# A change to a kernel

A Trainium2 kernel in raw Bass for eight cores. Each change is traced through the code before it is run; then its result is given, and at the end why.

## The inputs

From the reference program:

~~~python
D_MODEL = 1024
BATCH = 8
SEQ = 4096
DEPTH = 1
DA_HEADS = 4
DA_HEAD_DIM = 64
DA_V_DIM = 2 * DA_HEAD_DIM
DA_WIDTH = DA_HEADS * DA_V_DIM
QK_WIDTH = DA_HEADS * 2 * DA_HEAD_DIM
FT_GROUPS = 4
FT_GROUP_DIM = 128
FT_WIDTH = FT_GROUPS * FT_GROUP_DIM
MIX_WIDTH = DA_WIDTH + FT_WIDTH
IN_PROJ_WIDTH = 2 * QK_WIDTH + DA_WIDTH + FT_WIDTH
D_FF = 2816
CONV_WIDTH = 3
Q_BLOCK = 128
EPS = 1e-6
SUBLN_EPS = 1e-5
def setup_inputs(seed: int = 0) -> dict:
    key = jax.random.key(seed)
    ks = jax.random.split(key, 16)
    f32 = jnp.float32
    nrm = lambda k, shape, s: (jax.random.normal(k, shape, f32) * s)
    return {
        "x": jax.random.normal(ks[0], (BATCH, SEQ, D_MODEL), f32),
        "g_mix": 1.0 + nrm(ks[1], (DEPTH, D_MODEL), 0.02),
        "w_in": nrm(ks[2], (DEPTH, D_MODEL, IN_PROJ_WIDTH), D_MODEL ** -0.5),
        "lambda_q1": nrm(ks[3], (DEPTH, DA_HEAD_DIM), 0.1),
        "lambda_k1": nrm(ks[4], (DEPTH, DA_HEAD_DIM), 0.1),
        "lambda_q2": nrm(ks[5], (DEPTH, DA_HEAD_DIM), 0.1),
        "lambda_k2": nrm(ks[6], (DEPTH, DA_HEAD_DIM), 0.1),
        "g_subln": 1.0 + nrm(ks[7], (DEPTH, DA_V_DIM), 0.02),
        "w_ft": nrm(ks[8], (DEPTH, FT_GROUPS, FT_GROUP_DIM, FT_GROUP_DIM), FT_GROUP_DIM ** -0.5),
        "w_out": nrm(ks[9], (DEPTH, MIX_WIDTH, D_MODEL), MIX_WIDTH ** -0.5),
        "g_ffn": 1.0 + nrm(ks[10], (DEPTH, D_MODEL), 0.02),
        "w_up": nrm(ks[11], (DEPTH, D_MODEL, 2 * D_FF), D_MODEL ** -0.5),
        "w_conv": nrm(ks[12], (DEPTH, CONV_WIDTH, 2 * D_FF), CONV_WIDTH ** -0.5),
        "b_conv": nrm(ks[13], (DEPTH, 2 * D_FF), 0.01),
        "w_down": nrm(ks[14], (DEPTH, D_FF, D_MODEL), D_FF ** -0.5),
        "g_final": 1.0 + nrm(ks[15], (D_MODEL,), 0.02),
    }
~~~

## The kernel

This version passes the check below. Parts that the changes do not touch are left out, as marked.

~~~python
import math
from contextlib import ExitStack
import numpy as np
import concourse.bass as bass
import concourse.mybir as mybir
from concourse.bass_utils import run_bass_kernel_spmd
F32 = mybir.dt.float32
BF16 = mybir.dt.bfloat16
F16 = mybir.dt.float16
I32 = mybir.dt.int32
AF = mybir.ActivationFunctionType
ALU = mybir.AluOpType
AX = mybir.AxisListType
S_LEN = 4096
D = 1024
NT = S_LEN // 128
KC = D // 128
NH = 4
DFF = 2816
NCH = DFF // 128
EPS = 1e-6
SUBLN_EPS = 1e-5
LAMBDA_INIT = 0.8 - 0.6 * math.exp(0.0)
SLOPES = [2.0 ** (-8.0 * (h + 1) / NH) for h in range(NH)]
PI_IN = 3.1415925
FT_NORM = 1.0 / math.sqrt(4096.0 * 128.0)
def build_program():
# ... lines 28 to 30 left out
    x_d = dr("x", [S_LEN, D])
# ... lines 32 to 36 left out
    wout_d = dr("w_out", [D, D])
    gffn_d = dr("g_ffn", [D])
# ... lines 39 to 41 left out
    wdn_d = dr("w_down", [DFF, D])
    gfin_d = dr("g_final", [D])
    y_d = dr("y", [S_LEN, D], F32, "ExternalOutput")
    wup_s = nc.dram_tensor("wup_s", [NCH, 128, 2 * KC * 128], BF16).ap()
    y_s = nc.dram_tensor("y_s", [64, 128, 512], BF16).ap()
    with ExitStack() as st:
        def sb(name, shape, dt, stack=st):
            return stack.enter_context(nc.sbuf_tensor(name, shape, dt))
        def sem(name):
            return st.enter_context(nc.semaphore(name))
        mixT = sb("mixT", [128, 8, S_LEN], BF16)
        ident = sb("ident", [128, 128], BF16)
        gsub = sb("gsub", [128, 128], F32)
        wcv = sb("wcv", [128, 4, 2 * NCH], F32)
        lams = sb("lams", [128, 8], F32)
        nbias = sb("nbias", [128, 1], F32)
        pt = st.enter_context(nc.psum_tensor("pt", [128, 1024], BF16))
        pa = st.enter_context(nc.psum_tensor("pa", [128, 1024], F32))
        pb = st.enter_context(nc.psum_tensor("pb", [128, 1024], F32))
        pc = st.enter_context(nc.psum_tensor("pc", [128, 1536], F32))
# ... lines 62 to 65 left out
        with ExitStack() as phab:
            QT = sb("QT", [128, NH, S_LEN], BF16, phab)
            KT = sb("KT", [128, NH, S_LEN], BF16, phab)
            VA = sb("VA", [128, NT, NH, 129], BF16, phab)
            with ExitStack() as ph:
                NX = 3
# ... lines 72 to 79 left out
                s_x = [sem("a_x%d" % i) for i in range(NX)]
# ... lines 81 to 83 left out
                s_sq, s_var, s_ln, s_rstd, s_xn = sem("a_sq"), sem("a_var"), sem("a_ln"), sem("a_rstd"), sem("a_xn")
                s_tr, s_hT, s_proj, s_v = sem("a_tr"), sem("a_hT"), sem("a_proj"), sem("a_v")
# ... lines 86 to 94 left out
                def a_sync(e):
                    def load_x(t):
                        if t >= NX:
                            e.wait_ge(s_xn, t - NX + 1)
                        e.dma_start(out=xt[t % NX][:], in_=x_d[t * 128:(t + 1) * 128, :]).then_inc(s_x[t % NX], 16)
# ... lines 100 to 120 left out
                def a_tensor(e):
                    e.wait_ge(s_ident, 1)
                    for sp in range(NSP + 1):
                        for tt in range(4):
                            t = sp * 4 + tt
                            if sp < NSP:
# ... lines 127 to 129 left out
                                for kc in range(KC):
                                    ins = e.transpose(pt[:, kc * 128:(kc + 1) * 128], xn[t % 2][:, kc * 128:(kc + 1) * 128], ident[:])
                                ins.then_inc(s_tr, 1)
                            if sp > 0:
                                hs = (sp - 1) % 2
                                for oi in range(tt * 3, tt * 3 + 3):
# ... lines 136 to 144 left out
                                    for kc in range(KC):
                                        ins = e.matmul(pc[:, bank * 512:(bank + 1) * 512], lhsT=win_sb[:, kc, col0:col0 + 128], rhs=hT[hs][:, kc, :], start=(kc == 0), stop=(kc == KC - 1))
                                    ins.then_inc(s_proj, 1)
                            if sp < NSP:
# ... lines 149 to 154 left out
                                for kc in range(KC):
                                    ins = e.matmul(pv[:, 0:512], lhsT=hT[sp % 2][:, kc, tt * 128:(tt + 1) * 128], rhs=win_sb[:, kc, 1024:1536], start=(kc == 0), stop=(kc == KC - 1))
                                ins.then_inc(s_v, 1)
                def a_scalar(e):
# ... lines 159 to 169 left out
                    for sp in range(NSP + 1):
                        for tt in range(4):
# ... lines 172 to 179 left out
                            if sp > 0:
                                for oi in range(tt * 3, tt * 3 + 3):
                                    n = (sp - 1) * 12 + oi
                                    if on_scalar(oi):
                                        e.wait_ge(s_proj, n + 1)
                                        dst = (QT, KT)[oi // 4]
# ... lines 186 to 188 left out
                def a_vector(e):
# ... lines 190 to 202 left out
                    for sp in range(NSP + 1):
                        for tt in range(4):
# ... lines 205 to 207 left out
                            if sp > 0:
                                for oi in range(tt * 3, tt * 3 + 3):
                                    n = (sp - 1) * 12 + oi
                                    if not on_scalar(oi):
                                        e.wait_ge(s_proj, n + 1)
                                        src = pc[:, n % 3 * 512:(n % 3 + 1) * 512]
                                        cols = slice((sp - 1) * 512, sp * 512)
                                        dst = QT[:, oi % 4, cols] if oi < 4 else KT[:, oi % 4, cols] if oi < 8 else mixT[:, 4 + oi % 4, cols]
# ... lines 216 to 236 left out
            with ExitStack() as ph:
# ... lines 238 to 261 left out
                s_ot, s_ss, s_var, s_ln, s_rstd = sem("b_ot"), sem("b_ss"), sem("b_var"), sem("b_ln"), sem("b_rstd")
                s_on, s_tr, s_mix = sem("b_on"), sem("b_tr"), sem("b_mix")
# ... lines 264 to 290 left out
                def b_tensor(e):
                    def qk(si):
# ... lines 293 to 298 left out
                        for c in range(2):
                            ins = e.matmul(ps[:, c * 512:(c + 1) * 512], lhsT=KT[c * 64:(c + 1) * 64, h, kt * 128:(kt + 1) * 128], rhs=QT[c * 64:(c + 1) * 64, h, r * 512:(r + 1) * 512], start=True, stop=not inr)
                        if inr:
                            e.wait_ge(s_Bt, 4 * (h + 1))
                            for c in range(2):
                                ins = e.matmul(ps[:, c * 512:(c + 1) * 512], lhsT=ident16[:], rhs=Bt[:, a, :], start=False, stop=True)
                        ins.then_inc(s_qk, 1)
                    def av(si):
# ... lines 307 to 310 left out
                        for c in range(2):
                            for j in range(4):
# ... lines 313 to 315 left out
                                ins = e.matmul(acc_ap(idx), lhsT=Eb[:, si % 3, c, j * 128:(j + 1) * 128], rhs=VA[:, kt, h, :], start=(opens and idx % 3 == 0), stop=(closes(r, kt) and idx in (2, 5, 7)))
# ... lines 317 to 319 left out
                    def turn(m):
                        e.wait_ge(s_on, 4 * (m + 1))
                        if m >= 1:
                            e.wait_ge(s_mix, m)
                        for j in range(4):
                            ins = e.transpose(pt[:, j * 128:(j + 1) * 128], on_t[:, j, :], ident[:])
                        ins.then_inc(s_tr, 1)
# ... lines 327 to 335 left out
                def b_scalar(e):
                    e.wait_ge(s_tabD, 3)
                    for h in range(NH):
                        for q in range(2):
                            ins = e.activation(out=fpm[:, h, q, :], in_=R2f[:], func=AF.Exp, scale=SLOPES[h] * (1 if q == 0 else -1))
                    ins.then_inc(s_fpm, 1)
                    e.wait_ge(s_tabD, 3 + 3 * NH)
                    def rstd(m):
# ... lines 344 to 346 left out
                        e.activation(out=ssb[:], in_=ssb[:], func=AF.Exp, scale=-0.5).then_inc(s_rstd, 1)
                    for si, (n, h, r, kt) in enumerate(steps):
                        a = kt - 4 * r
                        ps = pa if si % 2 == 0 else pb
# ... lines 351 to 353 left out
                        e.activation(out=Eb[:, si % 3, :, :].rearrange("p c n -> p (c n)"), in_=ps[:, 0:1024], func=AF.Exp, bias=colb[:, h, a + 28:a + 29], scale=0.125).then_inc(s_exp, 1)
# ... lines 355 to 357 left out
                def b_vector(e):
# ... lines 359 to 361 left out
                    e.tensor_copy(out=ident16[:], in_=ident[:]).then_inc(s_tabD, 1)
                    for h in range(NH):
                        e.tensor_scalar(out=colb[:, h, 0:28], in0=Rcol[:, 0:28], scalar1=SLOPES[h], scalar2=None, op0=ALU.mult).then_inc(s_tabD, 1)
                        e.tensor_scalar(out=colb[:, h, 32:60], in0=Rcol[:, 32:60], scalar1=-SLOPES[h], scalar2=None, op0=ALU.mult).then_inc(s_tabD, 1)
                        e.memset(colb[:, h, 28:32], 0.0).then_inc(s_tabD, 1)
                    e.wait_ge(s_tabD, 1)
                    def bias_tables(h):
                        for a in range(4):
# ... lines 370 to 375 left out
                            e.scalar_tensor_tensor(out=Tf[:], in0=Tf[:], scalar=-1.0, in1=Tf[:], op0=ALU.mult, op1=ALU.max).then_inc(s_Tf, 1)
                            e.wait_ge(s_Tf, 4 * k + 2)
                            e.tensor_tensor(out=Tf[:], in0=Tf[:], in1=Qr[:], op=ALU.add).then_inc(s_Tf, 1)
                            e.wait_ge(s_Tf, 4 * k + 3)
                            e.tensor_scalar(out=Tf[:], in0=Tf[:], scalar1=-8.0 * SLOPES[h], scalar2=None, op0=ALU.mult).then_inc(s_Tf, 1)
# ... lines 381 to 385 left out
                    for _, r in blocks:
                        num_before.append(num_before[-1] + (16 if r > 0 else 8))
                    def combine(m):
                        h, r = blocks[m]
                        for idx in range(8):
                            e.tensor_scalar(out=num[:, idx, :], in0=oul(0, idx), scalar1=fpm[:, h, 0, idx % 4:idx % 4 + 1], scalar2=None, op0=ALU.mult).then_inc(s_num, 1)
                        if r > 0:
                            for idx in range(8):
                                e.wait_ge(s_num, num_before[m] + idx + 1)
                                e.scalar_tensor_tensor(out=num[:, idx, :], in0=oul(1, idx), scalar=fpm[:, h, 1, idx % 4:idx % 4 + 1], in1=num[:, idx, :], op0=ALU.mult, op1=ALU.add).then_inc(s_num, 1)
# ... lines 396 to 398 left out
                        for idx in range(8):
                            e.tensor_scalar(out=Pn[:, idx, :], in0=num[:, idx, 0:128], scalar1=rden[:, idx:idx + 1], scalar2=None, op0=ALU.mult).then_inc(s_nrm, 1)
                        e.wait_ge(s_nrm, 9 * (m + 1))
                        e.scalar_tensor_tensor(out=o_t[:], in0=Pn[:, 4:8, :], scalar=lams[:, 4:5], in1=Pn[:, 0:4, :], op0=ALU.mult, op1=ALU.add).then_inc(s_ot, 1)
                        e.wait_ge(s_ot, m + 1)
                        for j in range(4):
                            e.scalar_tensor_tensor(out=junkB[:, j, :], in0=o_t[:, j, :], scalar=1.0, in1=o_t[:, j, :], op0=ALU.mult, op1=ALU.mult, accum_out=ssb[:, j:j + 1]).then_inc(s_ss, 1)
                        e.wait_ge(s_ss, 4 * (m + 1))
                        e.tensor_scalar(out=ssb[:], in0=ssb[:], scalar1=1.0 / 128, scalar2=SUBLN_EPS, op0=ALU.mult, op1=ALU.add).then_inc(s_var, 1)
                    def normalize(m):
                        h, r = blocks[m]
                        e.wait_ge(s_rstd, m + 1)
                        if m >= 1:
                            e.wait_ge(s_tr, m)
                        for j in range(4):
                            e.scalar_tensor_tensor(out=on_t[:, j, :], in0=o_t[:, j, :], scalar=ssb[:, j:j + 1], in1=gsub[:], op0=ALU.mult, op1=ALU.mult).then_inc(s_on, 1)
                        e.wait_ge(s_tr, m + 1)
                        e.tensor_copy(out=mixT[:, h, r * 512:(r + 1) * 512], in_=pt[:, 0:512]).then_inc(s_mix, 1)
                    bias_tables(0)
                    e.wait_ge(s_fpm, 1)
                    for si, (n, h, r, kt) in enumerate(steps):
                        if si + 2 < len(steps) and h + 1 < NH and si + 2 == inr_steps_of[h][-1]:
                            bias_tables(h + 1)
                        if closes(r, kt):
                            g = group_of(n, r, kt)
                            t = 0 if kt == NT - 1 else 1
                            if g >= 1 and kt != NT - 1 and n >= 1:
                                e.wait_ge(s_num, num_before[n])
                            for bk in range(3):
# ... lines 428 to 432 left out
                                e.tensor_copy(out=Oul[:, t, bk, 0:w_], in_=pc[:, bk * 512:bk * 512 + w_]).then_inc(s_oev, 1)
                            if kt == NT - 1:
# ... lines 435 to 437 left out
                        elif n >= 1 and kt == 26:
                            normalize(n - 1)
                    combine(len(blocks) - 1)
                    normalize(len(blocks) - 1)
                with nc.Block(no_gpsimd_drain=True) as block:
                    block.sync(b_sync)
                    block.gpsimd(b_pool)
                    block.tensor(b_tensor)
# ... lines 446 to 451 stand in the diff
            wfs = sb("wfs", [128, 4, 128], F32, ph)
            WC = sb("WC", [128, 256], F32, ph)
            G = sb("G", [128, 4, 256], BF16, ph)
            ci = sb("ci", [128, 128], I32, ph)
            ci2 = sb("ci2", [128, 2, 128], I32, ph)
            part_i = sb("part_i", [128, 1], I32, ph)
# ... lines 458 to 473 left out
            Y2 = [sb("Y2_%d" % i, [128, YC, 512], BF16, ph) for i in range(4)]
            SC128 = 2.0 * PI_IN / 128.0
            SC64 = 2.0 * PI_IN / 64.0
            SC4096 = 2.0 * PI_IN / 4096.0
            s_iota, s_prep, s_sin, s_wfs = sem("d_iota"), sem("d_prep"), sem("d_sin"), sem("d_wfs")
            s_gm, s_G, s_T2, s_phs, s_ph, s_MB = sem("d_gm"), sem("d_G"), sem("d_T2"), sem("d_phs"), sem("d_ph"), sem("d_MB")
            s_z, s_zev, s_y, s_yev = sem("d_z"), sem("d_zev"), sem("d_y"), sem("d_yev")
# ... lines 481 to 487 stand in the diff
                for b in range(NB1):
                    e.wait_ge(s_yev, b + 1)
                    e.dma_start(out=y_s[b, :, :], in_=Yb[b % 4][:]).then_inc(s_yst[b % 4], 16)
                for i in range(4):
                    e.wait_ge(s_yst[i], 16 * NB1 // 4)
                src = y_s.rearrange("b (r k) c -> r b k c", r=2)
                for q in range(NQ):
                    if q >= 4:
# ... lines 496 to 510 stand in the diff
                for g in range(4):
                    for ri in range(2):
                        c0 = g * 256 + ri * 128
                        ins = e.matmul(pa[:, c0:c0 + 128], lhsT=WC[:, ri * 128:(ri + 1) * 128], rhs=wfs[:, g, :], start=True, stop=True)
                ins.then_inc(s_gm, 1)
                e.wait_ge(s_G, 1)
                def step_z(b):
                    ps = pa[:, (b % 2) * 512:(b % 2 + 1) * 512]
                    if b >= 2:
                        e.wait_ge(s_zev, b - 1)
                    for g in range(4):
                        for ri in range(2):
                            ins = e.matmul(ps[ri * 64:(ri + 1) * 64, g * 128:(g + 1) * 128], lhsT=mixT[:, 4 + g, b:S_LEN:64], rhs=G[:, g, ri * 128:(ri + 1) * 128], start=(g == 0), stop=(g == 3))
                    ins.then_inc(s_z, 1)
                def step_y(b):
                    ps = pb[:, (b % 2) * 512:(b % 2 + 1) * 512]
# ... lines 527 to 531 left out
                    e.matmul(ps, lhsT=MB[:, b, :], rhs=Zb[b % 4][:], start=True, stop=True).then_inc(s_y, 1)
# ... lines 533 to 538 left out
                for q in range(NQ):
                    e.wait_ge(s_y2[q % 4], 32 * (q // 4 + 1))
                    for g in range(4):
                        m = 4 * q + g
                        ps = pc[:, (m % 3) * 512:(m % 3 + 1) * 512]
                        if m >= 3:
                            e.wait_ge(s_fA if (m - 3) % 2 == 0 else s_fD, (m - 3) // 2 + 1)
                        for k in range(YC):
                            ins = e.matmul(ps[:, k * 64:(k + 1) * 64], lhsT=Y2[q % 4][:, k, g * 128:(g + 1) * 128], rhs=T2[:], start=(k == 0), stop=(k == YC - 1))
# ... lines 548 to 554 stand in the diff
                    e.activation(out=WC[:, half * 128:(half + 1) * 128], in_=ci2[:, half, :], func=AF.Sin, scale=SC128, bias=nbias[:, 0:1]).then_inc(s_sin, 1)
                for c in range(4):
                    e.wait_ge(s_ph, c + 1)
                    e.activation(out=MB[:, c * 16:(c + 1) * 16, :], in_=PH[c % 2][:], func=AF.Sin, scale=SC4096, bias=nbias[:, 0:1]).then_inc(s_MB, 1)
                    if c == 0:
                        e.wait_ge(s_T2, 1)
                        e.activation(out=T2[:], in_=t2_i[:], func=AF.Sin, scale=SC64, bias=nbias[:, 0:1]).then_inc(s_T2, 1)
                for b in range(NB1):
                    e.wait_ge(s_y, b + 1)
                    if b >= 4:
                        e.wait_ge(s_yst[b % 4], 16 * (b // 4))
# ... lines 566 to 572 stand in the diff
                e.wait_ge(s_prep, 1)
                e.tensor_scalar(out=ci[:], in0=ci[:], scalar1=pcol[:, 0:1], scalar2=None, op0=ALU.mult).then_inc(s_prep, 1)
                e.wait_ge(s_prep, 2)
                e.tensor_single_scalar(out=ci2[:, 0, :], in_=ci[:], scalar=96, op=ALU.add).then_inc(s_prep, 1)
                e.tensor_single_scalar(out=row_i[:], in_=row_i[:], scalar=4095, op=ALU.bitwise_and).then_inc(s_prep, 1)
# ... lines 578 to 585 left out
                e.tensor_scalar(out=offc[:, 0:1], in0=ricol[:], scalar1=-1024.0, scalar2=3072.0, op0=ALU.mult, op1=ALU.add).then_inc(s_phs, 1)
                e.tensor_scalar(out=offc[:, 1:2], in0=ricol[:], scalar1=3072.0, scalar2=None, op0=ALU.mult).then_inc(s_phs, 1)
                e.tensor_scalar(out=offc[:, 2:3], in0=ricol[:], scalar1=-16.0, scalar2=48.0, op0=ALU.mult, op1=ALU.add).then_inc(s_phs, 1)
                e.tensor_copy(out=p64[:], in_=p64_i[:]).then_inc(s_phs, 1)
                e.wait_ge(s_phs, 8)
                e.tensor_scalar(out=offt[:, 0:64], in0=kp[:, 0:64], scalar1=0.0, scalar2=offc[:, 0:1], op0=ALU.mult, op1=ALU.add).then_inc(s_phs, 1)
                e.tensor_scalar(out=offt[:, 64:128], in0=kp[:, 64:128], scalar1=0.0, scalar2=offc[:, 1:2], op0=ALU.mult, op1=ALU.add).then_inc(s_phs, 1)
                e.tensor_scalar(out=t2_i[:], in0=t2_i[:], scalar1=p64[:, 0:1], scalar2=offc[:, 2:3], op0=ALU.mult, op1=ALU.add).then_inc(s_phs, 1)
# ... lines 594 to 596 left out
                e.tensor_scalar(out=G[:].rearrange("p g n -> p (g n)"), in0=pa[:], scalar1=FT_NORM, scalar2=None, op0=ALU.mult).then_inc(s_G, 1)
                for c in range(4):
                    if c >= 2:
                        e.wait_ge(s_MB, c - 1)
                    for i in range(16):
                        b = c * 16 + i
                        e.scalar_tensor_tensor(out=PH[c % 2][:, i, :], in0=kp[:], scalar=row[:, b:b + 1], in1=offt[:], op0=ALU.mult, op1=ALU.add).then_inc(s_phs, 1)
                    e.wait_ge(s_phs, 11 + 16 * (c + 1))
                    e.tensor_single_scalar(out=PH[c % 2][:], in_=PH[c % 2][:], scalar=4095, op=ALU.bitwise_and).then_inc(s_ph, 1)
                for b in range(NB1):
                    e.wait_ge(s_z, b + 1)
                    if b >= 4:
                        e.wait_ge(s_y, b - 3)
# ... lines 610 to 616 stand in the diff
                block.tensor(d_tensor)
# ... lines 618 to 793 stand in the diff
                    if g >= 4:
                        e.wait_ge(s_yn, g - 3)
                    e.activation(out=junkF[:], in_=x1[:, g % NX1, :], func=AF.Square, accum_out=ssE[:, j:j + 1]).then_inc(s_sqE, 1)
                    e.wait_ge(s_varE, g + 1)
                    e.activation(out=ssE[:, j:j + 1], in_=ssE[:, j:j + 1], func=AF.Ln).then_inc(s_lnE, 1)
                    e.wait_ge(s_lnE, g + 1)
# ... lines 800 to 888 stand in the diff
                block.tensor(f_tensor)
                block.scalar(f_scalar)
                block.vector(f_vector)
    return nc
def kernel(**inputs):
# ... lines 894 to 907 left out
    res = run_bass_kernel_spmd(nc, in_maps, core_ids=list(range(B)))
    return np.stack([np.asarray(r["y"], dtype=np.float32) for r in res.results], axis=0)
~~~

## The check

Each version is built for the chip and then run in the instruction-level simulator with its race detector on. The run must end, and the outputs must be finite and agree with the reference within bounds. A version can fail by a data race, a semaphore race, a deadlock, NaN or inf, wrong values, a read of memory that it has not written, or a refusal by the build. The simulator fills memory that was never written with NaN and refuses most reads of bytes that still belong to an earlier tile.

## Change 1, to the kernel above

~~~diff
--- before.py
+++ after.py
@@ -446,6 +446,10 @@
                     block.scalar(b_scalar)
                     block.vector(b_vector)
         Wdn = sb("Wdn", [128, NCH, D], BF16)
+        Wout = sb("Wout", [128, KC, D], BF16)
+        gfin = sb("gfin", [128, D], F32)
+        gffn = sb("gffn", [128, D], F32)
+        s_wd, s_wo, s_gf = sem("f_wd"), sem("f_wo"), sem("f_gf")
         with ExitStack() as ph:
             NB1 = 64
             YC = 8
@@ -481,7 +485,6 @@
             s_yst = [sem("d_yst%d" % i) for i in range(4)]
             s_y2 = [sem("d_y2_%d" % i) for i in range(4)]
             s_f, s_fA, s_fD = sem("d_f"), sem("d_fA"), sem("d_fD")
-            s_wd = sem("d_wd")
             NQ = 64 // YC
             def d_sync(e):
                 e.dma_start(out=wfs[:], in_=wft_d.rearrange("g c d -> c g d")).then_inc(s_wfs, 16)
@@ -496,15 +499,16 @@
                         e.wait_ge(s_f, 4 * (q - 3))
                     for ro in range(2):
                         e.dma_start(out=Y2[q % 4][ro * 64:(ro + 1) * 64, :, :], in_=src[ro, :, q * YC:(q + 1) * YC, :]).then_inc(s_y2[q % 4], 16)
-                e.wait_ge(s_wd, 16 * NCH)
+                e.dma_start(out=gfin[:], in_=gfin_d.partition_broadcast(128)).then_inc(s_gf, 16)
+                e.dma_start(out=gffn[:], in_=gffn_d.partition_broadcast(128)).then_inc(s_gf, 16)
             def d_pool(e):
                 e.iota(ci[:], pattern=[[1, 128]], base=0, channel_multiplier=0)
                 e.iota(part_i[:], pattern=[[0, 1]], base=0, channel_multiplier=1)
                 e.iota(row_i[:], pattern=[[1, NB1]], base=0, channel_multiplier=64)
                 e.iota(kp_i[:], pattern=[[0, 2], [1, 64]], base=0, channel_multiplier=0)
                 e.iota(t2_i[:], pattern=[[1, 64]], base=0, channel_multiplier=0).then_inc(s_iota, 1)
-                for i in range(NCH):
-                    e.dma_start(out=Wdn[:, i, :], in_=wdn_d[i * 128:(i + 1) * 128, :]).then_inc(s_wd, 16)
+                for c in range(4):
+                    e.dma_start(out=Wout[:, 2 * c:2 * c + 2, :], in_=wout_d[c * 256:(c + 1) * 256, :].rearrange("(k p) n -> p k n", p=128)).then_inc(s_wo, 16)
             def d_tensor(e):
                 e.wait_ge(s_sin, 2)
                 e.wait_ge(s_wfs, 16)
@@ -548,7 +552,9 @@
                         ins.then_inc(s_f, 1)
             def out_cols(m):
                 q, g = divmod(m, 4)
-                return mixT[:, 4 + g, :].rearrange("p (kb kq) -> p kq kb", kq=64)[:, q * YC:(q + 1) * YC, :]
+                return mixT[:, 4 + g, :].rearrange("p (kb kq) -> p kb kq", kq=64)[:, :, q * YC:(q + 1) * YC]
+            def out_sums(m):
+                return pc[:, (m % 3) * 512:(m % 3 + 1) * 512].rearrange("p (k n) -> p n k", k=YC)
             def d_scalar(e):
                 for half in range(2):
                     e.wait_ge(s_prep, 5 + half)
@@ -566,7 +572,7 @@
                     e.activation(out=Yb[b % 4][:], in_=pb[:, (b % 2) * 512:(b % 2 + 1) * 512], func=AF.Copy).then_inc(s_yev, 1)
                 for m in range(0, 4 * NQ, 2):
                     e.wait_ge(s_f, m + 1)
-                    e.activation(out=out_cols(m), in_=pc[:, (m % 3) * 512:(m % 3 + 1) * 512].rearrange("p (k n) -> p k n", k=YC), func=AF.Copy).then_inc(s_fA, 1)
+                    e.activation(out=out_cols(m), in_=out_sums(m), func=AF.Copy).then_inc(s_fA, 1)
             def d_vector(e):
                 e.wait_ge(s_iota, 1)
                 e.tensor_copy(out=pcol[:], in_=part_i[:]).then_inc(s_prep, 1)
@@ -610,7 +616,7 @@
                     e.tensor_copy(out=Zb[b % 4][:], in_=pa[:, (b % 2) * 512:(b % 2 + 1) * 512]).then_inc(s_zev, 1)
                 for m in range(1, 4 * NQ, 2):
                     e.wait_ge(s_f, m + 1)
-                    e.tensor_copy(out=out_cols(m), in_=pc[:, (m % 3) * 512:(m % 3 + 1) * 512].rearrange("p (k n) -> p k n", k=YC)).then_inc(s_fD, 1)
+                    e.tensor_copy(out=out_cols(m), in_=out_sums(m)).then_inc(s_fD, 1)
             with nc.Block(no_gpsimd_drain=True) as block:
                 block.sync(d_sync)
                 block.gpsimd(d_pool)
@@ -618,176 +624,157 @@
                 block.scalar(d_scalar)
                 block.vector(d_vector)
         with ExitStack() as ph:
-            NX1 = 5
-            Wout = sb("Wout", [128, KC, D], BF16, ph)
-            gfin = sb("gfin", [128, D], F32, ph)
-            gffn = sb("gffn", [128, D], F32, ph)
+            NX1 = 7
+            NB = 8
+            HU = 2 * NCH
             x1 = sb("x1", [128, NX1, D], F32, ph)
             xn2 = [sb("xn2_%d" % i, [128, D], BF16, ph) for i in range(2)]
-            h2T = sb("h2T", [128, KC, 514], BF16, ph)
             aT = sb("aT", [128, NCH, 512], BF16, ph)
             wup = [sb("wup%d" % i, [128, 2, KC, 128], BF16, ph) for i in range(3)]
-            tgv = [sb("tgv%d" % i, [128, 2, 256], F32, ph) for i in range(3)]
+            tgv = [sb("tgv%d" % i, [128, 2, 2, 256], F32, ph) for i in range(3)]
             junkF = sb("junkF", [128, D], BF16, ph)
             ssE = sb("ssE", [128, 4], F32, ph)
             ssF = sb("ssF", [128, 8], F32, ph)
-            hr = sb("hr", [128, KC, 8], BF16, ph)
-            s_gf = sem("f_gf")
-            s_wo = [sem("f_wo0"), sem("f_wo1")]
-            s_woD, s_woA = sem("f_woD"), sem("f_woA")
             s_x = [sem("f_xin%d" % i) for i in range(NX1)]
             s_y = [sem("f_y%d" % i) for i in range(NX1)]
             s_wup = [sem("f_wup%d" % i) for i in range(3)]
             s_outp, s_x1, s_sq, s_var, s_ln, s_rstd, s_xn = (sem("f_" + n) for n in ("outp", "x1", "sq", "var", "ln", "rstd", "xn"))
-            s_tr, s_h2T, s_halo = sem("f_tr"), sem("f_h2T"), sem("f_halo")
+            s_tr, s_h2T, s_edge = sem("f_tr"), sem("f_h2T"), sem("f_edge")
             s_up, s_ctr, s_cnv, s_silu, s_aT = sem("f_up"), sem("f_ctr"), sem("f_cnv"), sem("f_silu"), sem("f_aT")
             s_down, s_res, s_sqE, s_varE, s_lnE, s_rstdE, s_yn = (sem("f_" + n) for n in ("down", "res", "sqE", "varE", "lnE", "rstdE", "yn"))
-            fronts = [("tile", g) for g in range(4)] + [("halo", 0)] + [("tile", g) for g in range(4, NT)]
-            f_of = {g: k for k, (what, g) in enumerate(fronts) if what == "tile"}
-            F_HALO = 4
-            NB = 8
-            units = [(b, i, half) for b in range(NB) for i in range(NCH) for half in range(2)]
-            def front_tokens(k):
-                what, g = fronts[k]
-                if what == "halo":
-                    return slice(512, 512 + 7 * 512, 512), 7, x1[0:7, 4, :], 4
-                return slice(g * 128, (g + 1) * 128), 128, x1[:, g % NX1, :], g % NX1
-            def x1_uses(k):
-                slot = front_tokens(k)[3]
-                return sum(front_tokens(q)[3] == slot for q in range(k + 1))
+            HEAD = 5
+            up_buf = (pc, pa, pb)
+            def fronts_of(b):
+                return list(range(4 * b + HEAD, min(4 * b + HEAD + 4, NT)))
+            def banks(q):
+                return up_buf[q % 3][:, 0:1024].rearrange("p (h n) -> p h n", h=2)
             def f_sync(e):
                 def load_wup(n):
                     if n >= 3:
-                        e.wait_ge(s_up, 4 * (n - 2))
+                        e.wait_ge(s_up, 2 * (n - 2))
                     e.dma_start(out=wup[n % 3][:].rearrange("p a k c -> p (a k c)"), in_=wup_s[n % NCH, :, :]).then_inc(s_wup[n % 3], 16)
-                def load_x(k):
-                    tok, _, dst, slot = front_tokens(k)
-                    if k < 2:
-                        e.wait_ge(s_woD if k == 0 else s_woA, 4)
-                    elif k == f_of[4]:
-                        e.wait_ge(s_xn, F_HALO + 1)
-                    elif k > f_of[4]:
-                        g = fronts[k][1]
-                        e.wait_ge(s_y[slot], 16 * (g // NX1))
-                    e.dma_start(out=dst, in_=x_d[tok, :]).then_inc(s_x[slot], 16)
+                def load_x(T):
+                    if T >= NX1:
+                        e.wait_ge(s_y[T % NX1], 16 * (T // NX1))
+                    e.dma_start(out=x1[:, T % NX1, :], in_=x_d[T * 128:(T + 1) * 128, :]).then_inc(s_x[T % NX1], 16)
                 def store_y(g):
                     e.wait_ge(s_yn, g + 1)
                     e.dma_start(out=y_d[g * 128:(g + 1) * 128, :], in_=x1[:, g % NX1, :]).then_inc(s_y[g % NX1], 16)
-                e.dma_start(out=gfin[:], in_=gfin_d.partition_broadcast(128)).then_inc(s_gf, 16)
-                e.dma_start(out=gffn[:], in_=gffn_d.partition_broadcast(128)).then_inc(s_gf, 16)
-                for kc in range(0, KC, 2):
-                    if kc >= 2:
-                        e.wait_ge(s_woD, kc // 2)
-                    e.dma_start(out=x1[:, 0, :], in_=wout_d[kc * 128:(kc + 1) * 128, :]).then_inc(s_wo[0], 16)
-                for k in range(5):
-                    load_x(k)
+                for T in range(HEAD):
+                    load_x(T)
                 e.wait_ge(s_wupc, 16 * 2 * KC)
                 load_wup(0)
                 load_wup(1)
                 for b in range(NB):
+                    fr = fronts_of(b)
+                    for T in fr[0:2]:
+                        load_x(T)
                     for i in range(NCH):
                         n = b * NCH + i
                         if n + 2 < NB * NCH:
                             load_wup(n + 2)
                     for j in range(4):
-                        if b < NB - 1:
-                            load_x(f_of[4 * b + 4 + j])
                         store_y(4 * b + j)
+                        if j + 2 < len(fr):
+                            load_x(fr[j + 2])
                 for slot in range(NX1):
                     e.wait_ge(s_y[slot], 16 * len(range(slot, NT, NX1)))
             def f_pool(e):
-                for kc in range(1, KC, 2):
-                    if kc >= 3:
-                        e.wait_ge(s_woA, kc // 2)
-                    e.dma_start(out=x1[:, 1, :], in_=wout_d[kc * 128:(kc + 1) * 128, :]).then_inc(s_wo[1], 16)
-                for u, (b, i, half) in enumerate(units):
+                for i in range(NCH):
+                    e.dma_start(out=Wdn[:, i, :], in_=wdn_d[i * 128:(i + 1) * 128, :]).then_inc(s_wd, 16)
+                for u in range(NB * NCH):
+                    b, i = divmod(u, NCH)
                     if i == 0 and b >= 1:
-                        e.wait_ge(s_down, 8 * (b - 1) + 4 * (half + 1))
+                        e.wait_ge(s_down, 8 * b)
                     e.wait_ge(s_silu, u + 1)
                     e.wait_ge(s_cnv, 4 * (u + 1))
-                    e.tensor_tensor(out=aT[:, i, half * 256:half * 256 + 256], in0=tgv[u % 3][:, 0, :], in1=tgv[u % 3][:, 1, :], op=ALU.mult).then_inc(s_aT, 1)
+                    e.tensor_tensor(out=aT[:, i, :], in0=tgv[u % 3][:, 0, :, :].rearrange("p h n -> p (h n)"), in1=tgv[u % 3][:, 1, :, :].rearrange("p h n -> p (h n)"), op=ALU.mult).then_inc(s_aT, 1)
             def f_tensor(e):
-                def out_proj(k):
-                    tok, n, _, _ = front_tokens(k)
-                    pp = pa if k % 2 == 0 else pb
-                    if k >= 2:
-                        e.wait_ge(s_x1, k - 1)
-                    if k >= 5:
-                        b = fronts[k][1] // 4 - 1
-                        e.wait_ge(s_cnv, 4 * 2 * NCH * (b + 1))
+                def out_proj(T):
+                    pp = pa if T % 2 == 0 else pb
+                    if T >= 2:
+                        e.wait_ge(s_x1, T - 1)
                     for half in range(2):
                         for kc in range(KC):
-                            ins = e.matmul(pp[0:n, half * 512:(half + 1) * 512], lhsT=mixT[:, kc, tok], rhs=Wout[:, kc, half * 512:(half + 1) * 512], start=(kc == 0), stop=(kc == KC - 1))
+                            ins = e.matmul(pp[:, half * 512:(half + 1) * 512], lhsT=mixT[:, kc, T * 128:(T + 1) * 128], rhs=Wout[:, kc, half * 512:(half + 1) * 512], start=(kc == 0), stop=(kc == KC - 1))
                     ins.then_inc(s_outp, 1)
-                def turn(k):
-                    n = front_tokens(k)[1]
-                    e.wait_ge(s_xn, k + 1)
-                    if k >= 1:
-                        e.wait_ge(s_h2T, k)
+                def turn(T):
+                    e.wait_ge(s_xn, T + 1)
+                    if T >= 1:
+                        e.wait_ge(s_h2T, T)
                     for kc in range(KC):
-                        ins = e.transpose(pt[:, kc * 128:kc * 128 + n], xn2[k % 2][0:n, kc * 128:(kc + 1) * 128], ident[0:n, 0:n])
+                        ins = e.transpose(pt[:, kc * 128:(kc + 1) * 128], xn2[T % 2][:, kc * 128:(kc + 1) * 128], ident[:])
                     ins.then_inc(s_tr, 1)
-                e.wait_ge(s_woD, 4)
-                e.wait_ge(s_woA, 4)
-                for k in range(5):
-                    out_proj(k)
-                    turn(k)
+                def up(b, i, gv):
+                    q = 2 * i + gv
+                    n = b * HU + q
+                    if q >= 3:
+                        e.wait_ge(s_cnv, 2 * (n - 2))
+                    pp = banks(q)
+                    ck = b * NCH + i
+                    for half in range(2):
+                        if i == 0 and gv == 0:
+                            e.wait_ge(s_h2T, 4 * b + 3 if half == 0 else min(4 * b + 5, NT))
+                        lo, hi = b * 512 + half * 256 - 1, b * 512 + half * 256 + 257
+                        o = 0
+                        if lo < 0:
+                            lo, o = 0, 1
+                        hi = min(hi, S_LEN)
+                        for kc in range(KC):
+                            ins = e.matmul(pp[:, half, o:o + hi - lo], lhsT=wup[ck % 3][:, gv, kc, :], rhs=mixT[:, kc, lo:hi], start=(kc == 0), stop=(kc == KC - 1))
+                    ins.then_inc(s_up, 1)
+                def down(g):
+                    b, j = divmod(g, 4)
+                    if g >= 1:
+                        e.wait_ge(s_res, g)
+                    for half in range(2):
+                        for i in range(NCH):
+                            if j == 0 and half == 0:
+                                e.wait_ge(s_aT, b * NCH + i + 1)
+                            ins = e.matmul(pc[:, half * 512:(half + 1) * 512], lhsT=aT[:, i, j * 128:(j + 1) * 128], rhs=Wdn[:, i, half * 512:(half + 1) * 512], start=(i == 0), stop=(i == NCH - 1))
+                        ins.then_inc(s_down, 1)
+                e.wait_ge(s_wo, 64)
+                for T in range(HEAD):
+                    out_proj(T)
+                    if T >= 1:
+                        turn(T - 1)
+                turn(HEAD - 1)
                 for b in range(NB):
+                    e.wait_ge(s_x1, min(4 * b + HEAD, NT))
+                    if b >= 1:
+                        e.wait_ge(s_res, 4 * b)
                     for i in range(NCH):
-                        n = b * NCH + i
-                        for half in range(2):
-                            u = 2 * n + half
-                            pp = pa if u % 2 == 0 else pb
-                            if i == 0 and half == 0:
-                                e.wait_ge(s_h2T, 4 * b + 5)
-                                e.wait_ge(s_halo, 2 * b + 2)
-                                e.wait_ge(s_x1, 4 * b + 5)
-                            if half == 0:
-                                e.wait_ge(s_wup[n % 3], 16 * (n // 3 + 1))
-                            for gv in range(2):
-                                if u >= 2:
-                                    e.wait_ge(s_cnv, 4 * (u - 2) + 2 * gv + 2)
-                                for kc in range(KC):
-                                    ins = e.matmul(pp[:, gv * 512:gv * 512 + 258], lhsT=wup[n % 3][:, gv, kc, :], rhs=h2T[:, kc, half * 256:half * 256 + 258], start=(kc == 0), stop=(kc == KC - 1))
-                                ins.then_inc(s_up, 1)
+                        e.wait_ge(s_wup[(b * NCH + i) % 3], 16 * ((b * NCH + i) // 3 + 1))
+                        for gv in range(2):
+                            up(b, i, gv)
+                    fr = fronts_of(b)
+                    if fr:
+                        e.wait_ge(s_cnv, 2 * (HU * (b + 1) - 2))
+                        out_proj(fr[0])
+                    e.wait_ge(s_wd, 16 * NCH)
+                    e.wait_ge(s_cnv, 2 * (HU * (b + 1) - 1))
                     for j in range(4):
-                        g = 4 * b + j
-                        e.wait_ge(s_aT, 2 * NCH * b + 2 * NCH - (1 if j < 2 else 0))
-                        for half in range(2):
-                            if g >= 1 and half == 0:
-                                e.wait_ge(s_res, g)
-                            for i in range(NCH):
-                                ins = e.matmul(pc[:, half * 512:(half + 1) * 512], lhsT=aT[:, i, j * 128:(j + 1) * 128], rhs=Wdn[:, i, half * 512:(half + 1) * 512], start=(i == 0), stop=(i == NCH - 1))
-                            ins.then_inc(s_down, 1)
-                        if b < NB - 1:
-                            k = f_of[g + 4]
-                            out_proj(k)
-                            if j >= 1:
-                                turn(k - 1)
-                    if b < NB - 1:
-                        turn(f_of[4 * b + 7])
+                        down(4 * b + j)
+                        if j == 0:
+                            e.wait_ge(s_cnv, 2 * HU * (b + 1))
+                        if j + 1 < len(fr):
+                            out_proj(fr[j + 1])
+                        if j < len(fr):
+                            turn(fr[j])
             def f_scalar(e):
-                def square(k):
-                    n, src = front_tokens(k)[1:3]
-                    e.wait_ge(s_x1, k + 1)
-                    if k >= 2:
-                        e.wait_ge(s_tr, k - 1)
-                    c = k % 8
-                    e.activation(out=xn2[k % 2][0:n, :], in_=src, func=AF.Square, accum_out=ssF[0:n, c:c + 1]).then_inc(s_sq, 1)
-                    e.wait_ge(s_var, k + 1)
-                    e.activation(out=ssF[0:n, c:c + 1], in_=ssF[0:n, c:c + 1], func=AF.Ln).then_inc(s_ln, 1)
-                    e.wait_ge(s_ln, k + 1)
-                    e.activation(out=ssF[0:n, c:c + 1], in_=ssF[0:n, c:c + 1], func=AF.Exp, scale=-0.5).then_inc(s_rstd, 1)
-                def transposed(k):
-                    n = front_tokens(k)[1]
-                    e.wait_ge(s_tr, k + 1)
-                    what, g = fronts[k]
-                    dst = hr[:, :, 0:7] if what == "halo" else h2T[:, :, 1 + g % 4 * 128:1 + g % 4 * 128 + 128]
-                    if k >= 5:
-                        b = g // 4
-                        e.wait_ge(s_up, 4 * NCH * b)
-                        e.wait_ge(s_halo, 2 * b + 2)
-                    e.activation(out=dst, in_=pt[:].rearrange("p (k m) -> p k m", k=KC)[:, :, 0:n], func=AF.Copy).then_inc(s_h2T, 1)
+                def square(T):
+                    e.wait_ge(s_x1, T + 1)
+                    if T >= 2:
+                        e.wait_ge(s_tr, T - 1)
+                    c = T % 8
+                    e.activation(out=xn2[T % 2][:], in_=x1[:, T % NX1, :], func=AF.Square, accum_out=ssF[:, c:c + 1]).then_inc(s_sq, 1)
+                    e.wait_ge(s_var, T + 1)
+                    e.activation(out=ssF[:, c:c + 1], in_=ssF[:, c:c + 1], func=AF.Ln).then_inc(s_ln, 1)
+                    e.wait_ge(s_ln, T + 1)
+                    e.activation(out=ssF[:, c:c + 1], in_=ssF[:, c:c + 1], func=AF.Exp, scale=-0.5).then_inc(s_rstd, 1)
+                def transposed(T):
+                    e.wait_ge(s_tr, T + 1)
+                    e.activation(out=mixT[:, :, T * 128:(T + 1) * 128], in_=pt[:].rearrange("p (k m) -> p k m", k=KC), func=AF.Copy).then_inc(s_h2T, 1)
                 def final_rstd(g):
                     j = g % 4
                     e.wait_ge(s_res, g + 1)
@@ -800,89 +787,89 @@
                     e.activation(out=ssE[:, j:j + 1], in_=ssE[:, j:j + 1], func=AF.Exp, scale=-0.5).then_inc(s_rstdE, 1)
                 def silu(u):
                     e.wait_ge(s_cnv, 4 * u + 2)
-                    e.activation(out=tgv[u % 3][:, 0, :], in_=tgv[u % 3][:, 0, :], func=AF.Silu).then_inc(s_silu, 1)
-                for kc in range(1, KC, 2):
-                    e.wait_ge(s_wo[1], 16 * (kc // 2 + 1))
-                    e.activation(out=Wout[:, kc, :], in_=x1[:, 1, :], func=AF.Copy).then_inc(s_woA, 1)
-                for k in range(5):
-                    square(k)
-                    transposed(k)
+                    e.activation(out=tgv[u % 3][:, 0, :, :], in_=tgv[u % 3][:, 0, :, :], func=AF.Silu).then_inc(s_silu, 1)
+                for T in range(HEAD):
+                    square(T)
+                    if T >= 1:
+                        transposed(T - 1)
+                transposed(HEAD - 1)
                 e.wait_ge(s_wcv, 32)
                 for b in range(NB):
                     for i in range(NCH):
-                        for half in range(2):
-                            u = 2 * (b * NCH + i) + half
-                            pp = pa if u % 2 == 0 else pb
-                            if u >= 3:
-                                e.wait_ge(s_aT, u - 2)
-                            for gv in range(2):
-                                ch = i + gv * NCH
-                                e.wait_ge(s_up, 2 * u + gv + 1)
-                                e.activation(out=tgv[u % 3][:, gv, :], in_=pp[:, gv * 512 + 1:gv * 512 + 257], func=AF.Identity, scale=wcv[:, 1, ch:ch + 1], bias=wcv[:, 3, ch:ch + 1]).then_inc(s_ctr, 1)
-                            if i > 0 or half > 0:
-                                silu(u - 1)
-                    silu(2 * NCH * (b + 1) - 1)
+                        u = b * NCH + i
+                        if u >= 3:
+                            e.wait_ge(s_aT, u - 2)
+                        for gv in range(2):
+                            ch = i + gv * NCH
+                            e.wait_ge(s_up, 2 * u + gv + 1)
+                            e.activation(out=tgv[u % 3][:, gv, :, :], in_=banks(2 * i + gv)[:, :, 1:257], func=AF.Identity, scale=wcv[:, 1, ch:ch + 1], bias=wcv[:, 3, ch:ch + 1]).then_inc(s_ctr, 1)
+                        if i > 0:
+                            silu(u - 1)
+                    silu(NCH * (b + 1) - 1)
+                    fr = fronts_of(b)
+                    if fr:
+                        square(fr[0])
                     for j in range(4):
-                        g = 4 * b + j
-                        if b < NB - 1:
-                            k = f_of[g + 4]
-                            square(k)
-                            if j >= 1:
-                                transposed(k - 1)
-                        final_rstd(g)
-                    if b < NB - 1:
-                        transposed(f_of[4 * b + 7])
+                        final_rstd(4 * b + j)
+                        if j < len(fr):
+                            transposed(fr[j])
+                        if j + 1 < len(fr):
+                            square(fr[j + 1])
             def f_vector(e):
-                def residual(k):
-                    n, dst, slot = front_tokens(k)[1:4]
-                    pp = pa if k % 2 == 0 else pb
-                    e.wait_ge(s_x[slot], 16 * x1_uses(k))
-                    e.wait_ge(s_outp, k + 1)
-                    e.tensor_tensor(out=dst, in0=dst, in1=pp[0:n, :], op=ALU.add).then_inc(s_x1, 1)
-                    c = k % 8
-                    e.wait_ge(s_sq, k + 1)
-                    e.tensor_scalar(out=ssF[0:n, c:c + 1], in0=ssF[0:n, c:c + 1], scalar1=1.0 / D, scalar2=EPS, op0=ALU.mult, op1=ALU.add).then_inc(s_var, 1)
-                    e.wait_ge(s_rstd, k + 1)
-                    e.scalar_tensor_tensor(out=xn2[k % 2][0:n, :], in0=dst, scalar=ssF[0:n, c:c + 1], in1=gffn[0:n, :], op0=ALU.mult, op1=ALU.mult).then_inc(s_xn, 1)
-                for kc in range(0, KC, 2):
-                    e.wait_ge(s_wo[0], 16 * (kc // 2 + 1))
-                    e.tensor_copy(out=Wout[:, kc, :], in_=x1[:, 0, :]).then_inc(s_woD, 1)
-                e.memset(h2T[:, :, 0:1], 0.0).then_inc(s_halo, 1)
+                def residual(T):
+                    pp = pa if T % 2 == 0 else pb
+                    xs = x1[:, T % NX1, :]
+                    e.wait_ge(s_x[T % NX1], 16 * (T // NX1 + 1))
+                    e.wait_ge(s_outp, T + 1)
+                    e.tensor_tensor(out=xs, in0=xs, in1=pp[:], op=ALU.add).then_inc(s_x1, 1)
+                def normed(T):
+                    xs = x1[:, T % NX1, :]
+                    c = T % 8
+                    e.wait_ge(s_sq, T + 1)
+                    e.tensor_scalar(out=ssF[:, c:c + 1], in0=ssF[:, c:c + 1], scalar1=1.0 / D, scalar2=EPS, op0=ALU.mult, op1=ALU.add).then_inc(s_var, 1)
+                    e.wait_ge(s_rstd, T + 1)
+                    e.scalar_tensor_tensor(out=xn2[T % 2][:], in0=xs, scalar=ssF[:, c:c + 1], in1=gffn[:], op0=ALU.mult, op1=ALU.mult).then_inc(s_xn, 1)
                 e.wait_ge(s_gf, 32)
                 e.wait_ge(s_wcv, 32)
-                for k in range(5):
-                    residual(k)
-                e.wait_ge(s_h2T, 5)
-                e.tensor_copy(out=h2T[:, :, 513:514], in_=hr[:, :, 0:1]).then_inc(s_halo, 1)
+                for T in range(HEAD):
+                    residual(T)
+                    normed(T)
+                for buf in up_buf:
+                    e.memset(buf[:, 0:1], 0.0).then_inc(s_edge, 1)
+                e.wait_ge(s_edge, 3)
                 for b in range(NB):
+                    if b == NB - 1:
+                        for buf in up_buf:
+                            e.memset(buf[:, 512 + 257:512 + 258], 0.0).then_inc(s_edge, 1)
+                        e.wait_ge(s_edge, 6)
                     for i in range(NCH):
-                        for half in range(2):
-                            u = 2 * (b * NCH + i) + half
-                            pp = pa if u % 2 == 0 else pb
-                            for gv in range(2):
-                                ch = i + gv * NCH
-                                e.wait_ge(s_ctr, 2 * u + gv + 1)
-                                e.scalar_tensor_tensor(out=tgv[u % 3][:, gv, :], in0=pp[:, gv * 512:gv * 512 + 256], scalar=wcv[:, 0, ch:ch + 1], in1=tgv[u % 3][:, gv, :], op0=ALU.mult, op1=ALU.add).then_inc(s_cnv, 1)
-                                e.wait_ge(s_cnv, 4 * u + 2 * gv + 1)
-                                e.scalar_tensor_tensor(out=tgv[u % 3][:, gv, :], in0=pp[:, gv * 512 + 2:gv * 512 + 258], scalar=wcv[:, 2, ch:ch + 1], in1=tgv[u % 3][:, gv, :], op0=ALU.mult, op1=ALU.add).then_inc(s_cnv, 1)
-                    if b < NB - 1:
-                        e.wait_ge(s_up, 4 * NCH * (b + 1))
-                        e.tensor_copy(out=h2T[:, :, 0:1], in_=h2T[:, :, 512:513]).then_inc(s_halo, 1)
-                        if b < NB - 2:
-                            e.tensor_copy(out=h2T[:, :, 513:514], in_=hr[:, :, b + 1:b + 2]).then_inc(s_halo, 1)
-                        else:
-                            e.memset(h2T[:, :, 513:514], 0.0).then_inc(s_halo, 1)
+                        u = b * NCH + i
+                        for gv in range(2):
+                            n = 2 * u + gv
+                            ch = i + gv * NCH
+                            dst = tgv[u % 3][:, gv, :, :]
+                            src = banks(2 * i + gv)
+                            e.wait_ge(s_ctr, n + 1)
+                            e.scalar_tensor_tensor(out=dst, in0=src[:, :, 0:256], scalar=wcv[:, 0, ch:ch + 1], in1=dst, op0=ALU.mult, op1=ALU.add).then_inc(s_cnv, 1)
+                            e.wait_ge(s_cnv, 2 * n + 1)
+                            e.scalar_tensor_tensor(out=dst, in0=src[:, :, 2:258], scalar=wcv[:, 2, ch:ch + 1], in1=dst, op0=ALU.mult, op1=ALU.add).then_inc(s_cnv, 1)
+                    fr = fronts_of(b)
+                    if fr:
+                        residual(fr[0])
+                        normed(fr[0])
                     for j in range(4):
                         g = 4 * b + j
                         xs = x1[:, g % NX1, :]
                         e.wait_ge(s_down, 2 * (g + 1))
                         e.tensor_tensor(out=xs, in0=xs, in1=pc[:, 0:1024], op=ALU.add).then_inc(s_res, 1)
-                        if b < NB - 1:
-                            residual(f_of[g + 4])
                         e.wait_ge(s_sqE, g + 1)
                         e.tensor_scalar(out=ssE[:, j:j + 1], in0=ssE[:, j:j + 1], scalar1=1.0 / D, scalar2=EPS, op0=ALU.mult, op1=ALU.add).then_inc(s_varE, 1)
+                        if j + 1 < len(fr):
+                            residual(fr[j + 1])
                         e.wait_ge(s_rstdE, g + 1)
                         e.scalar_tensor_tensor(out=xs, in0=xs, scalar=ssE[:, j:j + 1], in1=gfin[:], op0=ALU.mult, op1=ALU.mult).then_inc(s_yn, 1)
+                        if j + 1 < len(fr):
+                            normed(fr[j + 1])
             with nc.Block(no_gpsimd_drain=True) as block:
                 block.sync(f_sync)
                 block.gpsimd(f_pool)
~~~

### Trace

1. Hunks in order.
 - New persistent `Wout`, `gfin`, `gffn` and semaphores `s_wd`, `s_wo`, `s_gf`, allocated before the Fourier phase.
 - `d_sync` drops its `s_wd` wait and loads `gfin`, `gffn`; `d_pool` loads `Wout` instead of `Wdn`.
 - `out_cols`/`out_sums` swap the loop order of the evacuation from `pc` into `mixT`.
 - Last phase: `NX1` 5 to 7, `h2T` and `hr` removed, `tgv` doubled; normalised tiles go back into `mixT`; up-projection rotates over `pc`, `pa`, `pb`, two banks each; edge columns come from `memset` in PSUM with `s_edge`.

2. Evacuation order. `out_cols(m)` is now [128, 64, 8] (kb, kq); `out_sums(m)` turns (k n) with k=8, n=64 into [128, 64, 8]. For m=0, element (n,k) still goes to column n*64+k, as before. Shapes agree; the mapping is unchanged.

3. Weight loads. `Wout[:, 2*c:2*c+2, :]` for c=0..3 takes rows c*256..c*256+255 as (k p). Four DMAs give `s_wo` = 64, and `e.wait_ge(s_wo, 64)` waits for all. They are issued from Pool, where a casting DMA is allowed. The two gain loads give 32 and `e.wait_ge(s_gf, 32)` closes them. `Wdn`: 22 loads, closed by `e.wait_ge(s_wd, 16 * NCH)` before the first `down`.

4. x1 slots. T=7 (`fronts_of(0)` = 5,6,7,8, index 2) is loaded after `store_y(0)`, slot 0, waiting for `s_y[0]` at 16. T=8 follows `store_y(1)`. At b=3, T=17 and 18 need stores 10 and 11, both issued in b=2. At b=6 the list is 29..31; at b=7 it is empty. No cycle on the sync queue.

5. Do the queues deadlock around `down`? For b=0: tensor issues `out_proj(5)`, `down(0)`, `out_proj(6)`, `turn(5)`, `down(1)`, and so on. Vector does residual(5), normed(5), the `s_res` add, residual(6), the output, normed(6). Scalar does square(5), final_rstd(0), transposed(5), square(6). `turn(5)` needs `s_xn` 6, from normed(5), which needs only square(5). normed(6) needs square(6), behind transposed(5), behind `turn(5)`. Every producer precedes its consumer.

6. Reuse of `mixT`. `transposed(T)` overwrites all eight rows of tile T after `out_proj(T)` read them; the chain is outp, x1, xn, tr. `up` for half 0 reads columns to 512b+256, tile 4b+2, closed by `s_h2T` 4b+3. Half 1 reads into tile 4b+4, closed by 4b+5, or 32 at b=7.

7. PSUM rotation at the block end. q=41 is `pb`, 42 is `pc`, 43 is `pa`. `out_proj(fr[0])` has odd T and uses `pb` after `2 * (HU * (b + 1) - 2)`, so q=41 is consumed. `down` uses `pc` after q=42; `out_proj(fr[1])` uses `pa` after all. At the next block, `s_x1` and `s_res` release all three. Within a block, q waits for both taps of q-3. These reuses close.

8. `tgv` and `aT`. Slot u%3 is refilled only after `s_aT` reaches u-2. Pool multiplies after `s_silu` u+1 and `s_cnv` 4(u+1), and begins block b after `s_down` 8b. Pool operands are all SBUF. These close.

9. Edge columns. Vector issues `memset(buf[:, 0:1])` after normed(4). Only vector waits on `s_edge`. Is tensor ordered behind it? `up(0,0,0)` follows `turn(4)`, which needs `s_xn` 5; that increment precedes the memsets, and no later tensor wait for q=0 covers them. The matmul writes columns 1..257 of `pc` and the memset column 0: disjoint bytes, same bank. At b=7 the window is wider: tensor starts on `s_res` 28 while vector must still finish varE, rstdE and the output of tile 27 before `memset(buf[:, 769:770])`. Half 1 writes 257 columns of that bank meanwhile. The Trainium skill (PSUM page) says TensorE and VectorE on one bank and quadrant at once collide even at disjoint columns. So a bank conflict is open here.

10. Does the data at the edges survive? `start` clears bits, not data, so column 0 stays zero at b=0 and column 769 at b=7. At b=0 `lo` is clipped with o=1; at b=7 `hi` is clipped to 4096, width 257. Values would be right without a collision.

11. Space per partition, in bytes. Kept throughout: `mixT` 65536, `ident` 256, `gsub` 512, `wcv` 704, `lams` 32, `nbias` 4: 67044. `Wdn` 45056 gives 112100. `Wout` 16384 and two gains 8192 give 136676.

12. Last phase, new: `x1` 7*4096 = 28672, `xn2` 4096, `aT` 22528, `wup` 12288, `tgv` 3*2*2*256*4 = 12288, `junkF` 2048, `ssE`+`ssF` 48: 81968. Total 218644. The SBUF page gives 224 KiB active less 16 KiB of descriptor scratch, about 208 KiB = 212992. The new total is 5652 over.

13. Does the same count contradict the passing code? Old last phase: `x1` 20480, `Wout` 16384, gains 8192, `xn2` 4096, `h2T` 8224, `aT` 22528, `wup` 12288, `tgv` 6144, `junkF` 2048, 48, `hr` 128: 100560. With 112100 it is 212660, which is 332 under 212992. The limit and the old version agree. The change frees 8352 and adds 8192 for `x1` and 6144 for `tgv`: net 5984, more than the spare 332. Omitted lines could only add tiles. Whether line 28 sets another scratch size is not shown.

14. Fourier phase: the persistent set grows by 24576. `Y2` alone is 32768, on 136676; the remaining sizes are partly left out, so no total is formed.

15. Weighing. The space overflow in the last phase depends on no schedule and would be met when the program is built, before any run. The unordered edge memsets would come next, as a bank conflict in the simulator, if the space were there. The forecast is a refusal by the build for lack of SBUF, with some doubt because the scratch size is set in unseen lines.

Verdict before the run: the build refuses it (chance of passing: 27 in 100).

### Result

The version failed with a data race.

~~~text
PsumBankConflict: PSUM bank conflict (core 0): PE WRITE(pc) and the earlier DVE WRITE(pc) both use PSUM bank 5, partitions 0-31, and nothing orders them: the earlier instruction is DVE instruction #1746 and engine PE is only synchronized with DVE instructions through #1745.
Prior Instruction I-34245 : DVE Memset out=[dt.float32@pc_set:[[1536, 128], [1, 1]]] mode=Const constant=0  update:S[f_edge]++1
Current Instruction I-23929 :  PE Matmult out=[dt.float32@pc_set+1:[[1536, 128], [1, 257]]] in=[dt.bfloat16@mixT_set:[[32768, 128], [1, 257]], dt.bfloat16@wup0_set:[[2048, 128], [1, 128]]] start_tensor_calc=True stop_tensor_calc=False tile_size=(128, 128) tile_position=(0, 0) 
~~~

## Trying a fix

Step 9 found it: DVE #1746 is the first `s_edge` memset, on `pc`; PE knows DVE only through #1745, `normed(4)`, when it writes `pc` column 1. `f_tensor` must wait for `s_edge` 3 at b=0 and, for the same slip at column 769, 6 at b=7.

~~~diff
--- before.py
+++ after.py
@@ -742,4 +742,8 @@
                 for b in range(NB):
                     e.wait_ge(s_x1, min(4 * b + HEAD, NT))
+                    if b == 0:
+                        e.wait_ge(s_edge, 3)
+                    if b == NB - 1:
+                        e.wait_ge(s_edge, 6)
                     if b >= 1:
                         e.wait_ge(s_res, 4 * b)
~~~

Each set of three memsets now completes before its block's first `up`, while earlier readers of the banks are covered by vector's own waits. No cycle appears: the first set follows `normed(4)`, and the second needs only tile 27's output, whose matmuls precede the new wait. Counts 4 to 6 come long after the wait for 3. The remaining risk is how the simulator treats a memset column in a bank whose bits `start` clears. Chance of passing: 88 in 100.

The patched version passed the check.

The run confirms that the tensor waits on `s_edge` order both sets of memsets, and that no further fault shows in the simulator; the patched version was not run on a chip. The patch cures the fault without undoing any of the change. It gives up one overlap: at `b=7` tensor is held until vector has finished tile 27's output. The two waits were tested together, so neither is proven alone.

## Why change 1 failed

Two engines on one PSUM bank and quadrant need ordering, whether or not their columns are disjoint; the rule is the message's and the PSUM page's. Before the change the edge column was a `memset` into `h2T`, in SBUF, and tensor waited on its semaphore, `s_halo`.

A chip has the same hazard: the page reports an error and mostly dropped VectorE writes when the accesses overlap. At `b=0` eight transposes separate them, so overlap is uncertain; at `b=7` the memsets may come while up-projection is already running (not run).

The trace in hindsight. Step 9 had the right pair, bank rule and missing tensor wait; step 15 ranked it second. The misjudgement lies in steps 12, 13 and 15. The sum 218644 recounts correctly, but the version was built and simulated, so 212992 was not the limit that applied. The printed code does not show which scratch size was reserved; 218644 is still below 224 KiB, 229376 bytes.

Step 13 said "The limit and the old version agree". An old total of 212660 only proves that the limit is at least that; fitting 332 bytes below a number does not confirm the number. The same step conceded that the scratch size was not known, yet step 15 still forecast the overflow first, keeping only "some doubt" for the scratch size.

By contrast, the race was settled by print: `s_edge` appears in no wait of the failing `f_tensor`, and `normed(T)` stands before the memsets. Step 9's second case, the column 769 memsets at `b=7`, was also a real gap by the same rule; the patched version orders it through `s_edge` 6.

To carry over. When an engine presets a few PSUM columns in the bank and quadrant of a matmul's output, look for a wait in the tensor stream on the preset's own increment or on one that is ordered after it, since an earlier increment from the same engine does not cover it. A kernel that fits just under an assumed SBUF limit does not confirm that limit.
